# A change to a kernel

A Trainium2 kernel in raw Bass. Each change is traced through the code before it is run; then its result is given, and at the end why.

## The inputs

From the reference program:

~~~python
D_MODEL = 1024
BATCH = 1
SEQ = 512
DEPTH = 2
GRID_W = 64
CTX_LEN = 256
N_EVEN = (DEPTH + 1) // 2
N_ODD = DEPTH // 2
EPS = 1e-6
NA_HEADS = 8
NA_DH = 64
NA_W = NA_HEADS * NA_DH
NA_WIN_R = 8
NA_WIN_C = 16
DN_HEADS = 4
DN_DK = 128
DN_DV = 128
DN_QK_W = DN_HEADS * DN_DK
DN_W = DN_HEADS * DN_DV
DN_CONV_W = 2 * DN_QK_W + DN_W
DN_CONV = 5
DN_CHUNK = 64
MIX0_W = NA_W + DN_W
OFF_DN = 3 * NA_W
OFF_AB = OFF_DN + DN_CONV_W
OFF_Z = OFF_AB + 4 * DN_HEADS
IN0_W = OFF_Z + MIX0_W
HY_W = D_MODEL
HY_ORDER = 2
HY_DIRS = 2
HY_CONV = 3
HY_EMB = 33
HY_BANDS = (HY_EMB - 1) // 2
HY_FFN = 64
HY_TARGET = 1e-2
HY_DECAY_MIN = math.log(HY_TARGET) / 1.5
HY_DECAY_MAX = math.log(HY_TARGET) / 0.3
IN1_W = (HY_ORDER + 1) * HY_W + HY_W
N_MIXERS = 2
NORM_EPS = 1e-6
N_HEADS = 16
N_KV_HEADS = 4
HEAD_DIM = D_MODEL // N_HEADS
KV_GROUP = N_HEADS // N_KV_HEADS
Q_BLOCK = 128
ROPE_THETA = 10000.0
ROPE_PAIRS = HEAD_DIM // 4
RWKV_HEAD = 64
RWKV_HEADS = D_MODEL // RWKV_HEAD
def setup_inputs(seed=0):
    out = dict(first_inputs(seed))
    for name, value in second_inputs(seed + 1).items():
        if name != "x":
            out[name + "_2"] = value
    return out
def setup_inputs(seed=0):
    import zlib
    import numpy as np
    out = dict(_drawn_inputs(seed))
    spreads = {}
    factors = {'rwkv_k_k_2': 4.462, 'rwkv_ln_g_2': 4.603, 'rwkv_ln_b_2': 4.345}
    for name, (base, spread) in spreads.items():
        noise = np.random.default_rng([zlib.crc32(name.encode()), seed]).standard_normal(out[name].shape)
        drawn = base * np.exp(spread * noise) if base else spread * noise
        out[name] = jnp.asarray(drawn.astype(out[name].dtype))
    for name, factor in factors.items():
        out[name] = (out[name] * factor).astype(out[name].dtype)
    return out
~~~

## The kernel

This version passes the check below. Parts that the changes do not touch are left out, as marked.

~~~python
import math
from contextlib import ExitStack
import numpy as np
import concourse.bass as bass
from concourse import mybir
F32 = mybir.dt.float32
ALU = mybir.AluOpType
ACT = mybir.ActivationFunctionType
AX = mybir.AxisListType
ADD, SUB, MUL, MAX, MIN = ALU.add, ALU.subtract, ALU.mult, ALU.max, ALU.min
D = 1024
KT = 8
NX = 512
NC = 256
NT = NX + NC
RNG = ((0, NX), (NX, NC))
# ... lines 17 to 20 left out
MEM = 49100
class Sig:
    def __init__(self, sem, owner):
        self.sem, self.owner, self.n, self.count = sem, owner, 0, {}
    def up(self, *key, by=1):
        self.n += by
        self.count[key] = self.n
        if self.owner is not None:
            self.owner.last = (self.sem, self.n)
        return self.sem, by
    def at(self, *key):
        return self.sem, self.count.get(key, 0)
class Quiet:
    def then_inc(self, *_):
        return self
    def wait_ge(self, *_):
        return self
# ... lines 38 to 41 left out
    def activation(self, *_, **k):
        return self
    def tensor_tensor(self, *_, **k):
        return self
    def tensor_scalar(self, *_, **k):
        return self
    def scalar_tensor_tensor(self, *_, **k):
        return self
# ... lines 50 to 61 left out
    def dma_start(self, *_, **k):
        return self
# ... lines 64 to 66 left out
    def wait_ge(self, sem, value):
        assert value > 0 or isinstance(self.h, Quiet), (self.name, sem)
        if self.seen.get(id(sem), 0) < value:
            self.h.wait_ge(sem, value)
            self.seen[id(sem)] = value
# ... lines 72 to 74 left out
        self.mem = es.enter_context(nc.sbuf_tensor("mem", [128, MEM], F32))
# ... lines 76 to 90 left out
    def alloc(self, n):
        a = self.mem[:, self.top:self.top + n]
        self.top += n
        assert self.top <= MEM, self.top
        return a
    def a3(self, x, y):
        return self.alloc(x * y).rearrange("p (a b) -> p a b", b=y)
    def sig(self, name, owner=None):
        s = self.sigs.get(name)
        if s is None:
            s = self.sigs[name] = Sig(self.es.enter_context(self.nc.semaphore(name)), None)
        s.owner = self.eng[owner] if owner else None
        return s
    def fetch(self, view, src):
        self.ring.fetch(view, src)
    def take(self, view):
        return self.ring.take(view)
# ... lines 108 to 118 left out
        at, out = MEM - sum(sizes), []
# ... lines 120 to 124 left out
    def __init__(self, K, name, slots, tag=0):
        self.tag = tag
        self.K, self.name, self.slots, self.fetched, self.taken, self.spent_at = K, name, slots, 0, 0, {}
# ... lines 128 to 139 left out
        for sig, key in self.spent_at.get(n - m, ()):
            sp.wait_ge(*sig.at(*key))
        sp.h.dma_start(view(self.slots[self.slot(n)]), src).then_inc(*self.landed(n).up(self.tag, n, by=16))
    def take(self, view):
        n = self.taken
        self.taken += 1
        self.K.pe.wait_ge(*self.landed(n).at(self.tag, n))
        return n, view(self.slots[self.slot(n)])
# ... lines 148 to 168 left out
    for _ in weave(*streams):
# ... lines 170 to 214 left out
    P = np.zeros((128, 128))
# ... lines 216 to 229 left out
def C(K, n, j=None, w=128):
    o, n_ = CN[n]
    return K.cn[:, o:o + n_] if j is None else K.cn[:, o + j * w:o + (j + 1) * w]
def PVC(K, n, j=0, w=1):
    o, _ = PV[n]
# ... lines 235 to 237 left out
    o, _ = CN["eps"]
    return K.cn[:, o + i:o + i + 1]
def vacant(K, b):
    for sig, key in K.busy.get(b, ()):
        K.pe.wait_ge(*sig.at(*key))
def slabs(cols, mslab=2):
    nm = cols[1] // 128
    return [(cols[0] + m * 128, m, min(mslab, nm - m)) for m in range(0, nm, mslab)]
def linear_pe(K, tag, cols, act, ranges, banks, ev, beside=None, across=0):
    pe, lin, i = K.pe, K.sig("lin", "pe"), 0
    if across:
        (r0, rn), = ranges
# ... lines 250 to 274 left out
def linear_sp(K, w, cols, beside=None, tiles=2, skip=0):
    for c, m, n in slabs(cols)[skip:]:
        K.fetch(kn(n * 128), wsrc(w, c, n * 128))
        for _ in range(tiles if beside else 0):
            next(beside, None)
# ... lines 280 to 282 left out
        for ri, (r0, rn) in enumerate(ranges):
# ... lines 284 to 286 left out
ALL = tuple(range(8))
def setup(K):
    K.busy = {}
    K.cn = K.alloc(_cnn)
    K.pvt = K.alloc(_pvn)
    K.xall = K.alloc(KT * NT)
    K.xt = K.xall[:, 0:KT * NX].rearrange("p (k n) -> p k n", n=NX)
    K.xc = K.xall[:, KT * NX:KT * NT].rearrange("p (k n) -> p k n", n=NC)
    rows = K.alloc(1024)
    K.rows, K.rowmem = [rows[:, 0:512], rows[:, 512:1024]], rows[:, 0:512]
    K.csmem, K.spare = K.alloc(512), K.alloc(1)
    K.cs = {n: K.csmem[:, j * 256:j * 256 + 256].rearrange("p (a b) -> p a b", b=32) for j, n in enumerate(("c", "c2"))}
    K.mv = {n: K.a3(nt, 2) for n, (_, nt, _) in MODS.items()}
# ... lines 300 to 306 left out
    def act():
        for n in ("c", "c2"):
            K.act.wait_ge(*zero.at(n))
            K.act.h.activation(K.cs[n][:, :, 0:2], PVC(K, n, 0, 16).rearrange("p (a b) -> p a b", b=2), ACT.Silu).then_inc(*gate.up(n))
# ... lines 311 to 319 left out
def mod_stream(K, banks, bq, jobs, ring=None):
    ring = ring or K.ring
    if bq in banks:
        plan = [x for i in range(len(jobs)) for x in ((i, None), (None, i))]
    else:
        plan = [(i if i < len(jobs) else None, i - 1 if i else None) for i in range(len(jobs) + 1)]
# ... lines 326 to 328 left out
    bank = lambda i: banks[i % len(banks)]
# ... lines 330 to 367 left out
        for i, _ in plan:
# ... lines 369 to 376 left out
def modulated(K, name, i):
    return K.sig("mod_out", "dve").at(name, i * 8 + 4)
def scaled(K, name, i_sh, o):
    return (lambda k, ri: o[:, k, ri:ri + 1]), (lambda k, ri: K.mv[name][:, i_sh * 8 + k, ri:ri + 1])
def scales(K, name, i_sh, i_sc, g, o=None):
    mv, sc = K.mv[name], K.sig("scales", "dve")
# ... lines 383 to 389 left out
class Norm:
    def __init__(self, K, tag, src, ranges, ready, sq, acc, rs, banks, gain=None):
        self.K, self.tag, self.src, self.ready, self.sq, self.acc, self.rsb, self.banks = K, tag, src, ready, sq, acc, rs, banks
# ... lines 393 to 410 left out
        K, tag, sqs, pl, part = self.K, self.tag, self.sqs, self.pl, self.part
# ... lines 412 to 423 left out
    def sums(self):
        K, tag, sqs, sm, pl, part = self.K, self.tag, self.sqs, self.sm, self.pl, self.part
# ... lines 426 to 436 left out
        R = self.sets()[:len(self.R)]
# ... lines 438 to 443 left out
        K, tag = self.K, self.tag
        K.act.h.activation(q, ss, ACT.Ln, bias=E_(K, EPS6), scale=1.0 / D).then_inc(*self.rs.up(tag, *name, 0))
        K.act.wait_ge(*self.rs.at(tag, *name, 0))
        K.act.h.activation(q, q, ACT.Exp, scale=-0.5).then_inc(*self.rs.up(tag, *name, 1))
    def chain(self):
        K, tag, V, ml, q, r = self.K, self.tag, self.K.dve, self.ml, self.gain[3], self.rsb
# ... lines 450 to 460 left out
        r0, rn = self.R[ri][1]
        return self.rsb[:, r0:r0 + rn]
    def apply(self, dst, post, late=()):
        return apply_norm(self.K, self.tag, self.src, dst, [x for _, x in self.R], self.factors, post, late)
def apply_norm(K, tag, src, dst, ranges, factors, post, late, first=0):
    ml, out = K.sig("nrm_mul", "dve"), K.sig("nrm_out", "act")
    for sig, key in late:
        K.act.wait_ge(*sig.at(*key))
    for ri, (r0, rn) in sorted(enumerate(ranges), key=lambda x: x[0] != first):
# ... lines 470 to 482 left out
def XR(K, m, r0):
    return K.xt[:, m, :] if r0 == 0 else K.xc[:, m, :]
def residual(K, tag, name, gi, cols, ranges, banks, beside=None, ready=None):
    lin, ev = K.sig("lin", "pe"), K.sig("res", "dve")
    K.dve.wait_ge(*modulated(K, name, gi))
    for i, m, ri, r0, rn, p in linear_tiles(K, cols, ranges, banks):
# ... lines 489 to 493 left out
        K.dve.h.scalar_tensor_tensor(out=x, in0=p, scalar=K.mv[name][:, gi * 8 + m, ri:ri + 1], in1=x, op0=MUL, op1=ADD).then_inc(*ev.up(tag, i))
# ... lines 495 to 502 left out
    S = [m[:, i * 768:i * 768 + 768] for i in range(4)]
    return {"all": m, "S": [S[0:2], S[2:4]], "pt": [m[:, 3072:4608], m[:, 4608:6144]],
            "st": [[K.alloc(2) for _ in range(2)] for _ in range(4)]}
def attend(K, tag, pairs, R, ready, bias_in=None):
    jobs = [(p, t) for p in range(len(pairs)) for t in range(pairs[p].nqt)]
# ... lines 508 to 510 left out
    ex, pa, ov = (K.sig(f"at_{x}", "act") for x in ("exp", "copy2", "out"))
# ... lines 512 to 515 left out
    before = [sum(groups(j) for j in range(i)) for i in range(n)]
# ... lines 517 to 588 left out
        V = K.dve
# ... lines 590 to 635 left out
    def pool():
        for i in range(n):
            for o in range(2):
                w = R["S"][i % 2][o][:, 0:of(i).nt * 128]
                K.pool.wait_ge(*rc.at(tag, i, o))
                K.pool.h.tensor_scalar(w, w, stat(i, o, 1), None, MUL).then_inc(*nm.up(tag, i, o))
            yield
        yield
        yield
    first = [next(j for j in range(n) if jobs[j][0] == p) for p in range(len(pairs))]
# ... lines 646 to 648 left out
    I = K.ins
    mark0 = K.top
    K.id64 = K.alloc(64)
# ... lines 652 to 654 left out
    ot = K.a3(KT, NX)
# ... lines 656 to 658 left out
    mem = ot.rearrange("p k n -> p (k n)")
# ... lines 660 to 663 left out
    for _ in range(3):
# ... lines 665 to 674 left out
    K.top = mark1
    deltanet(K, ht, hap, ot)
    K.fence()
    K.top = mark1
    n = even_out(K, hap, ot)
    K.fence()
    K.top = mark0
    return n
def neighbourhood(K, ht, hap, ot):
    I, W = K.ins, K.ins["e_w_in"]
    qT, kT, vt = K.a3(4, NX), K.a3(4, NT), K.a3(6, 512)
    R = attention_memory(K)
# ... lines 687 to 690 left out
    lin, ea, ev = K.sig("lin", "pe"), K.sig("qk_copy", "act"), K.sig("v_copy", "dve")
# ... lines 692 to 694 left out
    col = lambda ap: ap.rearrange("p (c r) -> p c r", r=8)
# ... lines 696 to 710 left out
        for i, m, ri, r0, rn, p in linear_tiles(K, (0, 512), RNG[:1], ALL):
# ... lines 712 to 714 left out
        for i, m, ri, r0, rn, p in linear_tiles(K, (512, 512), RNG, ALL):
# ... lines 716 to 739 left out
    def result(p, ps):
        dst = by_col(ot[:, p, :])
        return [(dst[:, 8:64, :], col(ps[:, 0:448])), (dst[:, 0:8, :], col(ps[:, 448:512]))]
# ... lines 743 to 745 left out
    at_pe, at_dve, at_act, at_pool, first = attend(K, "na", pairs, R, [(ea, ("nk", 7)), (ev, ("nv", 11))], lambda p, o: (bad, (p, o)))
# ... lines 747 to 786 left out
def deltanet(K, ht, hap, ot):
    I, W = K.ins, K.ins["e_w_in"]
    qT, kT = K.a3(4, NX), K.a3(4, NT)
    kt, vt = K.a3(6, 512), K.a3(6, 512)
# ... lines 791 to 797 left out
    K.top = mark2
    delta_scan(K, ot, hap, qT, kT, kt, vt, G, BE, GC, EGC, E2, EGL)
def delta_inputs(K, ht, hap, qT, kT, kt, vt):
    W = K.ins["e_w_in"]
# ... lines 802 to 806 left out
    zero, lin, ones, tr = K.sig("dn_pad0", "pool"), K.sig("lin", "pe"), K.sig("dn_ones", "pe"), K.sig("dn_turn", "pe")
# ... lines 808 to 819 left out
    def pool():
        for i, s in enumerate(pad):
            K.pool.h.memset(s, 0.0).then_inc(*zero.up(i))
# ... lines 823 to 832 left out
    def sums(j):
        for ri, (r0, rn) in enumerate(ranges(j)):
            b = 4 + ri
            vacant(K, b)
            K.pe.wait_ge(*sil.at(j, 1))
            K.pe.h.matmul(K.ps[b][:, 0:rn], C(K, "ones"), sq[j % 3][:, r0:r0 + rn], start=True, stop=True).then_inc(*ones.up(j, ri))
            K.busy[b] = [(nrm, (j, ri))]
# ... lines 840 to 918 left out
def delta_gates(K, ht, G, BE, AB, T1, T2, ea, GC, EGC, GL, E2, EGL):
    W = K.ins["e_w_in"]
# ... lines 921 to 928 left out
        K.busy[4] = [(dv, ("ab",))]
# ... lines 930 to 941 left out
        K.act.h.activation(T2, T2, ACT.Exp, scale=-1.0).then_inc(*va.up("exp"))
        K.act.wait_ge(*va.at("exp"))
        K.act.h.activation(T2, T2, ACT.Ln, bias=E_(K, ONE)).then_inc(*va.up("ln"))
# ... lines 945 to 951 left out
        V = K.dve
# ... lines 953 to 977 left out
def delta_scan(K, ot, hap, qT, kT, kt, vt, G, BE, GC, EGC, E2, EGL):
    first = K.ring.fetched
# ... lines 980 to 987 left out
    S = K.rows
    gate, scl = K.sig("un_gate", "pool"), K.sig("un_scale", "pool")
    pr, ch = K.sig("un_prod", "pe"), K.sig("ch_prod", "pe")
# ... lines 991 to 995 left out
    on = lambda e: slice(64 * e, 64 * e + 64)
# ... lines 997 to 1010 left out
        K.busy[a] = [(ux, (d, i, "x"))] + ([(ex, (d, i, "qs"))] if x else [])
# ... lines 1012 to 1149 left out
    def product(bank, *terms):
        for h in range(4):
            ins = group(K.pe, K.ps[bank][:, HS[h]], [(l(h), r(h)) for l, r in terms])
        return ins
# ... lines 1154 to 1282 left out
    def pe():
        for h in range(4):
            vacant(K, h)
            K.pe.wait_ge(*sq.at(h, 0))
            K.pe.h.matmul(K.ps[h], C(K, "ones"), gm[h], start=True, stop=True).then_inc(*sm.up(h))
            K.busy[h] = [(sq, (h, 1))]
    def act():
        for sig, key in K.od_done:
            K.act.wait_ge(*sig.at(*key))
        for h in range(4):
            K.act.h.activation(gm[h], ot[:, 4 + h, :], ACT.Square).then_inc(*sq.up(h, 0))
        for h in range(4):
            K.act.wait_ge(*sm.at(h))
            K.act.h.activation(gm[h], K.ps[h], ACT.Ln, bias=E_(K, EPS6), scale=1.0 / 128).then_inc(*sq.up(h, 1))
            K.act.wait_ge(*sq.at(h, 1))
            K.act.h.activation(gm[h], gm[h], ACT.Exp, scale=-0.5).then_inc(*sq.up(h, 2))
    def dve():
        for h in range(4):
            K.dve.wait_ge(*sq.at(h, 2))
            K.dve.h.scalar_tensor_tensor(out=ot[:, 4 + h, :], in0=ot[:, 4 + h, :], scalar=PVC(K, "dn_g"), in1=gm[h], op0=MUL, op1=MUL).then_inc(*gn.up(h))
# ... lines 1303 to 1306 left out
def gate_and_out(K, tag, wz, zcols, wo, src, sil, mod, mods=None, banks=ALL, m0=0, ready=None):
    zs, zm, lin = K.sig("z_silu", "act"), K.sig("z_mul", "dve"), K.sig("lin", "pe")
# ... lines 1309 to 1313 left out
    def pe():
        linear_pe(K, tag + "z", zcols, hap, RNG[:1], banks, zs, m_pe)
        linear_pe(K, tag + "o", (0, 1024), gated, RNG[:1], banks, K.sig("res", "dve"), m_pe)
    def act():
        for i, m, ri, r0, rn, p in linear_tiles(K, zcols, RNG[:1], banks):
            K.act.wait_ge(*lin.at(tag + "z", i))
            if i >= 2:
                K.act.wait_ge(*zm.at(tag, m0 + i - 2))
            K.act.h.activation(sil[i % 2], p, ACT.Silu).then_inc(*zs.up(tag + "z", i))
    def dve():
        for i in range(8 - m0):
            K.dve.wait_ge(*zs.at(tag + "z", i))
            if ready:
                K.dve.wait_ge(*ready.at(i))
            K.dve.h.tensor_tensor(src[:, m0 + i, :], src[:, m0 + i, :], sil[i % 2], MUL).then_inc(*zm.up(tag, m0 + i))
            if m_dve:
                next(m_dve, None)
        if x_ready:
            K.dve.wait_ge(*x_ready[0].at(*x_ready[1]))
# ... lines 1333 to 1345 left out
def even_out(K, hap, ot):
    I = K.ins
# ... lines 1348 to 1363 left out
    done = residual(K, "eo", "e_mod_b", 2, (0, 1024), RNG[:1], ALL[:7], rest)
# ... lines 1365 to 1418 left out
    def pe(self, l):
        K = self.K
        vacant(K, l)
        for s in self.ld:
            K.pe.wait_ge(*s.at())
        if l:
            K.pe.wait_ge(*self.sa.at(0))
        K.pe.h.matmul(K.ps[l][0:64, :], self.w[l], self.src[l], start=True, stop=True).then_inc(*self.ff.up(l))
        K.busy[l] = [(self.sn, (l, 0))]
    def dve(self, l):
        K = self.K
        f, b = (PVC(K, f"{n}{l + 1}")[0:64, :] for n in "fb")
        K.dve.wait_ge(*self.ff.at(l))
        sine_dve(K, l, self.dst[l], K.ps[l][0:64, :], f, b, self.tmp[l])
    def act(self, l):
        self.K.act.wait_ge(*self.sn.at(l, 5))
        self.K.act.h.activation(self.dst[l], self.dst[l], ACT.Sin).then_inc(*self.sa.up(l))
def hyena(K, norm):
    I = K.ins
# ... lines 1438 to 1450 left out
    mix = long_convolutions(K, ht, yo, F, Fi, Fh, K.h2, xs, sq, hap, lf)
    K.act.wait_ge(*mix[0].at(*mix[1]))
    gate_and_out(K, "h", I["o_w_in"], (3072, 1024), I["o_w_out"], yo, sq, (hap, None))
    done = residual(K, "ho", "o_mod_b", 2, (0, 1024), RNG[:1], ALL)
# ... lines 1455 to 1467 left out
def long_convolutions(K, ht, yo, F, Fi, Fh, h2, xs, sq, hap, lf):
    I, wi = K.ins, K.ins["o_w_in"]
    G, Y = K.a3(8, 512), K.a3(8, 512)
# ... lines 1471 to 1475 left out
    half = [K.alloc(256) for _ in range(2)]
# ... lines 1477 to 1482 left out
    w3, ss, lin, gm, tu, fw, iv = (K.sig(n, "pe") for n in ("hy_w3", "hy_ss", "lin", "hy_G", "hy_turn", "hy_fwd", "hy_inv"))
# ... lines 1484 to 1491 left out
    order = {}
# ... lines 1493 to 1656 left out
    def dve():
        V = K.dve
        for it, hf, o in rounds:
# ... lines 1660 to 1684 left out
            for f in range(4):
                pa, pb = K.ps[2 * (f % 2)], K.ps[2 * (f % 2) + 1]
                gr, gi = G[:, f, :], G[:, 4 + f, :]
# ... lines 1688 to 1730 left out
class Seven:
    def __init__(self, K, tag, i, kt, w, mem, operand, out, bank):
        self.K, self.key, self.kt, self.w, self.operand, self.out, self.bank = K, (tag, i), kt, w, operand, out, bank
# ... lines 1734 to 1740 stand in the diff
    def take(self):
        self.n, s = self.K.take(lambda b: b[:, 0:self.kt * 512].rearrange("p (k n) -> p k n", n=256))
        s = s.rearrange("p (j h) n -> p j h n", h=2)
        self.a = lambda r, h: s[:, :, h - 1, r * 128 - 128:r * 128]
    def product(self, n):
        K, key = self.K, self.key
        vacant(K, self.bank[n])
        if n in (1, 2, 4):
            lhs = self.a(*{1: (1, 1), 2: (1, 2), 4: (2, 2)}[n])
        else:
            lhs = self.S[{5: 0, 6: 1, 7: 2, 3: 3}[n]]
            K.pe.wait_ge(*self.sm.at(key, n))
        group(K.pe, self.ps[n], ((lhs[:, j, :], self.operand(n, j)) for j in range(self.kt)), self.kt).then_inc(*self.pr.up(key, n))
        K.busy[self.bank[n]] = [(self.cp, (key,)) if n == 1 else (self.ou, (key, {2: "11", 3: "12", 4: "21", 5: "22", 6: "u2", 7: "u3"}[n]))]
        if n == 4:
            K.ring.spent(self.n, self.pr, key, 4)
    def sums(self):
# ... lines 1758 to 1765 stand in the diff
        P.h.tensor_tensor(S[1], S[0], a(1, 1), SUB).then_inc(*sm.up(key, 6))
        P.wait_ge(*sm.at(key, 6))
        P.h.tensor_tensor(S[3], a(1, 2), S[1], SUB).then_inc(*sm.up(key, 3))
    def first(self):
        K, key = self.K, self.key
        K.act.wait_ge(*self.pr.at(key, 1))
        if self.before:
            K.act.wait_ge(*self.ou.at(self.before, "u2"))
        K.act.h.activation(self.p1, self.ps[1], ACT.Copy).then_inc(*self.cp.up(key))
    def result(self, name):
# ... lines 1776 to 1780 left out
        if name == "12":
            V.wait_ge(*pr.at(key, 6))
            V.h.tensor_tensor(self.u2, self.p1, ps[6], ADD).then_inc(*ou.up(key, "u2"))
            V.wait_ge(*ou.at(key, "u2"))
            V.h.tensor_tensor(out["12"], self.u2, ps[5], ADD).then_inc(*ou.up(key, "u4"))
            V.wait_ge(*ou.at(key, "u4"))
            V.h.tensor_tensor(out["12"], out["12"], ps[3], ADD).then_inc(*ou.up(key, "12"))
        if name == "22":
            V.wait_ge(*pr.at(key, 7))
            V.h.tensor_tensor(self.u3, self.u2, ps[7], ADD).then_inc(*ou.up(key, "u3"))
            V.wait_ge(*ou.at(key, "u3"))
            V.h.tensor_tensor(out["22"], self.u3, ps[5], ADD).then_inc(*ou.up(key, "22"))
        if name == "21":
            V.wait_ge(*pr.at(key, 4))
            V.h.tensor_tensor(out["21"], self.u3, ps[4], ADD).then_inc(*ou.up(key, "21"))
SEVEN = (1, 2, 3, 5, 6, 7, 4)
# ... lines 1797 to 1802 stand in the diff
    name, tag = f"mod_b{l}", f"ff{l}"
    total = ranges[-1][0] + ranges[-1][1]
    w = total // 2
    ht = K.a3(KT, total)
    four = lambda: K.a3(4, w)
    ht1, ht2, ht4 = four(), four(), four()
    hd = {n: four() for n in (1, 2, 3, 4, 5, 6, 7)}
    mem = {"S": [K.alloc(2048) for _ in range(2)], "p1": [K.alloc(w) for _ in range(2)], "u2": K.alloc(w), "u3": K.alloc(w)}
    tmp = {n: K.alloc(w) for n in RESULTS}
    sg0 = K.top
    sg = {n: K.alloc(w) for n in RESULTS}
# ... lines 1814 to 1816 left out
    nrm, sv, pr = K.sig("nrm_out", "act"), K.sig("sv_out", "dve"), K.sig("sv_prod", "pe")
    tp, td = K.sig("ff_tpool", "pool"), K.sig("ff_tdve", "dve")
    sil, hid, res = K.sig("ff_silu", "act"), K.sig("ff_hid", "dve"), K.sig("res", "dve")
    half = lambda k, h: ht[:, k, h * w:h * w + w]
    def up_operand(n, j):
# ... lines 1822 to 1829 left out
        return {4: ht4[:, j, :], 5: ht1[:, j, :], 6: ht2[:, j, :], 7: half(2 * j, 1)}[n]
    def hidden_operand(c):
        def operand(n, j):
            if n in (1, 2, 3):
                K.pe.wait_ge(*hid.at(tag, c, j, {1: "11", 2: "21", 3: "22"}[n]))
            else:
                K.pe.wait_ge(*tp.at(tag, c, j, n))
            return hd[n][:, j, :]
        return operand
    chunks = [range(0, 4), range(4, 8), range(8, 11)]
    plan = []
    for c, pairs in enumerate(chunks):
# ... lines 1842 to 1857 stand in the diff
            if n == 1:
                u.take()
            u.product(n)
    def act():
        for i, (kind, c, j, m, u) in enumerate(units):
            if i != 1:
                u.first()
            if i == 0:
                units[1][4].first()
            if kind == "g":
                for n in RESULTS:
                    K.act.wait_ge(*sv.at(u.key, n))
                    K.act.h.activation(sg[n], sg[n], ACT.Silu).then_inc(*sil.up(tag, m, n))
    def sums():
# ... lines 1872 to 1881 left out
        for i, (kind, c, j, m, u) in enumerate(units):
            if i + 1 < len(units):
                units[i + 1][4].sums()
            if kind == "u":
                b11, b21, b22, t4, t1, t2, b12 = (hd[n][:, j, :] for n in (1, 2, 3, 4, 5, 6, 7))
# ... lines 1887 to 1890 left out
                P.h.tensor_tensor(t1, b12, b11, SUB).then_inc(*tp.up(tag, c, j, 5))
                P.wait_ge(*hid.at(tag, c, j, "22"))
                P.wait_ge(*tp.at(tag, c, j, 5))
                P.h.tensor_tensor(t2, b22, t1, SUB).then_inc(*tp.up(tag, c, j, 6))
                P.h.tensor_tensor(b12, b22, b12, SUB).then_inc(*tp.up(tag, c, j, 7))
# ... lines 1896 to 1908 stand in the diff
            V.wait_ge(*tp.at(tag, "h", j, 6))
            V.h.tensor_tensor(half(2 * j, 1), half(2 * j + 1, 1), half(2 * j, 1), SUB).then_inc(*td.up(tag, "h", j, 7))
            V.h.tensor_tensor(ht4[:, j, :], half(2 * j + 1, 0), ht2[:, j, :], SUB).then_inc(*td.up(tag, "h", j, 4))
        V.wait_ge(*modulated(K, name, 5))
        for i, (kind, c, j, m, u) in enumerate(units):
            if kind == "u" and c:
                V.wait_ge(*pr.at(last(c - 1).key, 4))
            for n in RESULTS:
                u.result(n)
                if kind == "u":
                    V.wait_ge(*sv.at(u.key, n))
                    V.wait_ge(*sil.at(tag, m, n))
# ... lines 1921 to 1927 stand in the diff
            if kind == "d":
                K.fetch(lambda b, n=j: b[:, 0:n * 512].rearrange("p (k n) -> p k n", n=256), wsrc(rows(c, j), m * 256, 256))
            else:
                K.fetch(kn(256), wsrc(wg if kind == "g" else wu, m * 256, 256))
    pe()
    act()
# ... lines 1934 to 1941 stand in the diff
    n.stats()
    K.fence()
    K.top = mark
    return n
def attention(K, nx, nc):
    I = K.ins
    mark1 = K.top
    ht = K.a3(KT, NT)
    ot = ht
    qT, kT, vt = K.a3(KT, NT), K.a3(2, NT), K.a3(6, 256)
    cos, sin = K.alloc(512), K.alloc(512)
    lr = [K.sig("ld_cos"), K.sig("ld_sin")]
    for s, dst, src in zip(lr, (cos, sin), ("cosT", "sinT")):
        K.act.h.dma_start(dst, I[src]).then_inc(*s.up(by=16))
# ... lines 1956 to 1971 left out
    R = attention_memory(K)
    pairs = []
    for p in range(8):
        for b, nt in ((0, 6), (512, 2)):
# ... lines 1976 to 1979 left out
            pairs.append(Pair(nt, nqt, lambda o, t, p=p, b=b: qT[64 * o:64 * o + 64, p, b + t * 128:b + t * 128 + 128], keys,
                              lambda o, t, k, p=p, b=b: vt[:, b // 128 + k, (p // 4 * 2 + o) * 64:(p // 4 * 2 + o) * 64 + 64],
# ... lines 1982 to 2000 stand in the diff
    K.fence()
    K.top = mark1
    return ffn(K, 0, RNG, n)
def attention_inputs(K, ht, qT, kT, vt, cos, sin, lr, hap):
    I = K.ins
    sq, rs, bb, cc = ([K.alloc(512) for _ in range(2)] for _ in range(4))
    lin, sm, rp = K.sig("lin", "pe"), K.sig("qk_sum", "pe"), K.sig("qk_rope", "pe")
    va, vc, rt, rc, ra = K.sig("qk_sq", "act"), K.sig("qk_nrm", "dve"), K.sig("qk_rot", "dve"), K.sig("qk_cos", "pool"), K.sig("qk_add", "pool")
    vcp = K.sig("v_copy", "dve")
    tiles = [(t, m, ri, r0, rn) for t, mt in (("q", 8), ("k", 2)) for m in range(mt) for ri, (r0, rn) in ((1, RNG[1]), (0, RNG[0]))]
# ... lines 2011 to 2085 left out
    def pool():
        K.pool.wait_ge(*lr[0].at())
        for i in range(1, n, 2):
            K.pool.wait_ge(*vc.at(i))
            if i >= 4:
                K.pool.wait_ge(*ra.at(i - 4))
            K.pool.h.tensor_tensor(cc[i // 2 % 2], bb[i // 2 % 2], cos, MUL).then_inc(*rc.up(i))
            K.pool.wait_ge(*rt.at(i))
            K.pool.wait_ge(*rc.at(i))
            K.pool.h.tensor_tensor(dst(i), dst(i), cc[i // 2 % 2], ADD).then_inc(*ra.up(i))
# ... lines 2096 to 2106 left out
def rwkv(K, norm):
# ... lines 2108 to 2118 left out
    lx, res = K.sig("ld_x"), K.sig("res", "dve")
    yo = K.yo
    K.ring.lend([(yo_done, (6,))], [(yo_done, (7,))], [(yo_done, (7,))])
    def ready(k, r0, rn):
# ... lines 2123 to 2125 left out
    wo = slabs((0, 1024))
# ... lines 2127 to 2131 left out
    done = residual(K, "ro", "mod_b1", 2, (0, 1024), RNG[:1], ALL)
# ... lines 2133 to 2137 left out
    n = ffn(K, 1, RNG[:1], n)
    ot = K.a3(KT, NX)
    n.apply(lambda k, r0, rn: ot[:, k, :], lambda k, ri, d: K.act.h.activation(d, d, ACT.Copy, scale=PVC(K, "final_g", k)))
    st = K.sig("st_out")
    for k in range(KT):
        K.sp.wait_ge(*K.sig("nrm_out", "act").at("m1", 0, k))
        K.sp.h.dma_start(K.ins["out"][:, k, :], ot[:, k, :]).then_inc(*st.up(k, by=16))
    K.sp.wait_ge(*st.at(KT - 1))
# ... lines 2146 to 2152 stand in the diff
    lin, out, sp_ = K.sig("lin", "pe"), K.sig("pj_out", "act"), K.sig("spill")
    st = [K.sig(f"st_rkv{i}") for i in range(4)]
    mixes = [mix1, K.xall.rearrange("p (k n) -> p k n", n=NT)]
# ... lines 2156 to 2162 stand in the diff
            e.wait_ge(*nrm.at("m0", ri, k))
            e.h.tensor_tensor(xx[:, k, a + 1:z - 1], u[:, k, a:z - 2], u[:, k, a + 2:z], ADD).then_inc(*sig.up(k, r0, 0))
            e.h.tensor_copy(xx[:, k, a:a + 1], u[:, k, a + 1:a + 2]).then_inc(*sig.up(k, r0, 1))
            e.h.tensor_copy(xx[:, k, z - 1:z], u[:, k, z - 2:z - 1]).then_inc(*sig.up(k, r0, 2))
    def lerp(n, k):
        _, j, _, _, rngs, _ = jobs[n]
        w = rngs[-1][0] + rngs[-1][1]
        K.dve.h.scalar_tensor_tensor(out=mixes[n % 2][:, k, 0:w], in0=xx[:, k, 0:w], scalar=PVC(K, "mix", j * 8 + k), in1=u[:, k, 0:w], op0=MUL, op1=ADD).then_inc(*lp.up(j, k))
    def normed(k, q):
        for ri, (r0, rn) in enumerate(RNG):
            K.dve.h.tensor_tensor(u[:, k, r0:r0 + rn], norm.src(k, r0, rn), q[ri], MUL).then_inc(*nml.up("m0", ri, k))
    def dve():
        q = [norm.factors(K.dve, ri) for ri in range(2)]
        normed(0, q)
        for k in range(KT):
            if k + 1 < KT:
                normed(k + 1, q)
            if k % 2 == 0:
                neighbours(K.dve, shd, k)
            K.dve.wait_ge(*(shp if k % 2 else shd).at(k, NX, 2))
            K.dve.h.scalar_tensor_tensor(out=xx[:, k, :], in0=xx[:, k, :], scalar=0.5, in1=u[:, k, :], op0=MUL, op1=SUB).then_inc(*shd.up("xx", k))
            K.dve.wait_ge(*shd.at("xx", k))
            lerp(0, k)
# ... lines 2186 to 2196 stand in the diff
            linear_pe(K, tag, (0, cols), mixed, rngs, ALL, out, across=0 if n else 3)
    def act():
        t = 0
        K.act.wait_ge(*tsc[0].at(*tsc[1]))
        for k in range(KT):
            for ri, (r0, rn) in enumerate(RNG):
# ... lines 2203 to 2220 stand in the diff
        for tag, j, w, cols, rngs, _ in jobs:
# ... lines 2222 to 2231 stand in the diff
        self.K, self.key, self.before, self.R, self.lane, self.d = K, key, before, R, lane, d
        self.lraw, self.np, self.n, self.id64 = lraw, np_, np_ * 128, id64
        self.mk, self.pr = K.sig(f"inv_mask{lane}", "pool"), K.sig(f"inv_prod{lane}", "pe")
# ... lines 2235 to 2277 left out
    def dve(self, b):
        K, key, n = self.K, self.key, self.np
        U = self.R["U"]
        K.dve.wait_ge(*self.pr.at(key, "t"))
        K.dve.h.tensor_tensor(m3(U[:, 0:self.n]), bm(self.id64, 2 * n), m3(K.ps[b + 1][:, 0:self.n]), SUB).then_inc(*self.u.up(key, 0))
        yield
        for l in range(1, 6):
            yield
            K.dve.wait_ge(*self.pr.at(key, "u", l))
            K.dve.wait_ge(*self.u.at(key, l - 1))
            K.dve.h.tensor_tensor(split(U, n), split(U, n), both(K, b, n), SUB).then_inc(*self.u.up(key, l))
            yield
    def act(self, b):
        K, key, n = self.K, self.key, self.np
        yield
        for l in range(1, 6):
            K.act.wait_ge(*self.pr.at(key, "v", l))
            K.act.h.activation(self.R["T"][:, 0:self.n], K.ps[b + 2][:, 0:self.n], ACT.Copy).then_inc(*self.cp.up(key, "T", l))
            K.act.wait_ge(*self.pr.at(key, "p", l))
            K.act.h.activation(split(self.R["P"], n), both(K, b, n), ACT.Copy).then_inc(*self.cp.up(key, "P", l))
            yield
            yield
    def done(self):
        return self.u, (self.key, 5)
# ... lines 2302 to 2331 left out
class Scan:
    def __init__(self, K, hw, ha, hg, id64):
# ... lines 2334 to 2348 left out
        for d in range(2):
            L = {"kr": sc(2 * NT), "kd": sc(NT), "b": sc(NT), "kk": sc(1024), "lr": sc(1024)}
# ... lines 2351 to 2489 left out
    def front_dve(self, hp):
# ... lines 2491 to 2508 left out
        for d in range(2):
            L = self.lane[d]
# ... lines 2511 to 2543 left out
    def front_pool(self, hp):
# ... lines 2545 to 2548 left out
        for d in range(2):
            L = self.lane[d]
# ... lines 2551 to 2569 left out
    def inverse(self, hp, d, x):
        K, L = self.K, self.lane[d]
        key, n = ("rw", hp, d, x), PAIRS[1 - x][1]
        before = ("rw", hp, d, 0) if x else ("rw", hp - 1, d, 1) if hp else None
        return Inverse64(K, key, before, L, d, d, m3(L["L"][:, 0:n * 128]), n, self.id64)
    def work_pe(self, hp, d):
        K, fd, fg, fa, wp, wa, wd = self.K, self.fd, self.fg, self.fa, self.wp, self.wa, self.wd
        L, P, b = self.lane[d], K.pe, 3 * d
        for x in range(2):
# ... lines 2579 to 2581 left out
            nb, rk = chunky(L["lr"], 0, 128), chunky(L["lr"], 0, 128, 64)
# ... lines 2583 to 2596 left out
            if x:
                keys = L["kr"].rearrange("p (a n) -> p a n", n=NT)
                P.wait_ge(*fd.at(hp, d, "rt"))
                wide = by_rows(K, b, "chunks", 128, 0, 128)
# ... lines 2601 to 2676 left out
    def work_dve(self, hp, d):
# ... lines 2678 to 2681 left out
        for x in range(2):
# ... lines 2683 to 2706 left out
            cols = slice(p0 * 128, p0 * 128 + w)
# ... lines 2708 to 2712 left out
            wide = wc[:, 2 * p0:2 * (p0 + n)].rearrange("p (i e) -> p e i", e=2).unsqueeze(3).broadcast_to([128, 2, n, 64])
# ... lines 2714 to 2840 left out
    def finish_pool(self, hp):
        K, wd, sg = self.K, self.wd, self.sg
        G = K.pool
# ... lines 2844 to 2864 left out
def col(v):
# ... lines 2866 to 2928 left out
def head_weights(i):
    o = np.zeros((8, 128, 384), np.float32)
    def cols(w):
# ... lines 2932 to 2954 left out
def kernel(**inputs):
# ... lines 2956 to 2963 left out
    spill = nc.dram_tensor("spill", (128, 8, 512), F32).ap()
# ... lines 2965 to 2970 left out
~~~

## The check

Each version is built for the chip and then run in the instruction-level simulator with its race detector on. The run must end, and the outputs must be finite and agree with the reference within bounds. A version can fail by a data race, a semaphore race, a deadlock, NaN or inf, wrong values, a read of memory that it has not written, or a refusal by the build. The simulator fills memory that was never written with NaN and refuses most reads of bytes that still belong to an earlier tile.

## Change 1, to the kernel above

~~~diff
--- before.py
+++ after.py
@@ -1734,7 +1734,8 @@
         p = i % 2
         self.ps = {n: K.ps[b][:, 0:w] for n, b in bank.items()}
         self.before = (tag, i - 2) if i >= 2 else None
-        self.S = [mem["S"][p][:, n * 512:n * 512 + kt * 128].rearrange("p (j n) -> p j n", n=128) for n in range(4)]
+        self.S_free = (tag, i - len(mem["S"])) if i >= len(mem["S"]) else None
+        self.S = [mem["S"][i % len(mem["S"])][:, n * 512:n * 512 + kt * 128].rearrange("p (j n) -> p j n", n=128) for n in range(4)]
         self.p1, self.u2, self.u3 = mem["p1"][p][:, 0:w], mem["u2"][:, 0:w], mem["u3"][:, 0:w]
         self.pr, self.sm = K.sig("sv_prod", "pe"), K.sig("sv_sum", "pool")
         self.cp, self.ou = K.sig("sv_first", "act"), K.sig("sv_out", "dve")
@@ -1758,8 +1759,8 @@
         K, key, S, P, sm = self.K, self.key, self.S, self.K.pool, self.sm
         a = self.a
         P.wait_ge(*K.ring.landed(self.n).at(K.ring.tag, self.n))
-        if self.before:
-            P.wait_ge(*self.pr.at(self.before, 4))
+        if self.S_free:
+            P.wait_ge(*self.pr.at(self.S_free, 7))
         P.h.tensor_tensor(S[0], a(2, 1), a(2, 2), ADD).then_inc(*sm.up(key, 5))
         P.h.tensor_tensor(S[2], a(1, 1), a(2, 1), SUB).then_inc(*sm.up(key, 7))
         P.wait_ge(*sm.at(key, 5))
@@ -1797,6 +1798,55 @@
 RESULTS = ("11", "12", "22", "21")
 def seven_order(n):
     return [(i, p) for p in (1, 2) for i in range(2)] + [(i, p) for i in range(2) for p in SEVEN[2:]] + [(i, p) for i in range(2, n) for p in SEVEN]
+def seven_banks(order, n):
+    bank = [{} for _ in range(n)]
+    for q, (i, p) in enumerate(order):
+        bank[i][p] = q % 8
+    return bank
+def halves(ranges):
+    w = (ranges[-1][0] + ranges[-1][1]) // 2
+    return [[(ri, max(h * w - r0, 0), max(r0 - h * w, 0), min(r0 + rn, h * w + w) - max(r0, h * w)) for ri, (r0, rn) in enumerate(ranges) if r0 < h * w + w and r0 + rn > h * w] for h in range(2)]
+def added(K, key, name, col, m, ranges, h, src):
+    res = K.sig("res", "dve")
+    for ri, x0, at, n in halves(ranges)[h]:
+        x = XR(K, m, ranges[ri][0])[:, x0:x0 + n]
+        K.dve.h.scalar_tensor_tensor(out=x, in0=src[:, at:at + n], scalar=K.mv[name][:, col + m, ri:ri + 1], in1=x, op0=MUL, op1=ADD).then_inc(*res.up(*key, m, h, ri))
+    res.count[(*key, m, h)] = res.n
+def added_last(*key):
+    return lambda K: (lambda ri, k: (K.sig("res", "dve"), (*key, k, 0 if k % 2 and ri == 0 else 1)))
+def out_by_sevens(K, tag, name, gi, w, ranges, operand, mem, out, turns, ready):
+    width = (ranges[-1][0] + ranges[-1][1]) // 2
+    order = seven_order(4)
+    units = [Seven(K, tag, i, 4, width, mem, operand, out, b) for i, b in enumerate(seven_banks(order, 4))]
+    sv = K.sig("sv_out", "dve")
+    def pe():
+        for i, n in order:
+            if n == 1:
+                units[i].take()
+            units[i].product(n)
+    def act():
+        for u in units:
+            u.first()
+    def pool():
+        units[0].sums()
+        turns()
+        for u in units[1:]:
+            u.sums()
+    def dve():
+        K.dve.wait_ge(*modulated(K, name, gi))
+        for sig, key in ready:
+            K.dve.wait_ge(*sig.at(*key))
+        for i, u in enumerate(units):
+            for n in RESULTS:
+                u.result(n)
+                K.dve.wait_ge(*sv.at(u.key, n))
+                added(K, (tag,), name, gi * 8, 2 * i + int(n[0]) - 1, ranges, int(n[1]) - 1, out[n])
+    pe()
+    act()
+    pool()
+    dve()
+    linear_sp(K, w, (0, 1024))
+    return added_last(tag)(K)
 def ffn(K, l, ranges, norm):
     I = K.ins
     mark = K.top
@@ -1842,16 +1892,13 @@
         plan += [(kind, c, j, m) for j, m in enumerate(pairs) for kind in "gu"]
         plan += [("d", c, len(pairs), m) for m in range(4)]
     order = seven_order(len(plan))
-    bank = [{} for _ in plan]
-    for q, (i, n) in enumerate(order):
-        bank[i][n] = q % 8
+    bank = seven_banks(order, len(plan))
     units = []
     for i, (kind, c, j, m) in enumerate(plan):
         kt, operand = (j, hidden_operand(c)) if kind == "d" else (4, up_operand)
         out = {"g": sg, "u": {"11": hd[1][:, j % 4, :], "12": hd[7][:, j % 4, :], "21": hd[2][:, j % 4, :], "22": hd[3][:, j % 4, :]}, "d": tmp}[kind]
         units.append((kind, c, j, m, Seven(K, tag, i, kt, w, mem, operand, out, bank[i])))
     last = lambda c: units[sum(2 * len(p) + 4 for p in chunks[:c + 1]) - 1][4]
-    spans = [[(ri, max(h * w - r0, 0), max(r0 - h * w, 0), min(r0 + rn, h * w + w) - max(r0, h * w)) for ri, (r0, rn) in enumerate(ranges) if r0 < h * w + w and r0 + rn > h * w] for h in range(2)]
     def pe():
         for i, n in order:
             u = units[i][4]
@@ -1896,13 +1943,6 @@
                 P.wait_ge(*hid.at(tag, c, j, "21"))
                 P.wait_ge(*tp.at(tag, c, j, 6))
                 P.h.tensor_tensor(t4, b21, t2, SUB).then_inc(*tp.up(tag, c, j, 4))
-    def added(u, c, m, r, h, src):
-        for ri, x0, at, n in spans[h]:
-            x = XR(K, 2 * m + r, ranges[ri][0])[:, x0:x0 + n]
-            if c:
-                K.dve.wait_ge(*res.at(tag, c - 1, 2 * m + r, h, ri))
-            K.dve.h.scalar_tensor_tensor(out=x, in0=src[:, at:at + n], scalar=K.mv[name][:, 40 + 2 * m + r, ri:ri + 1], in1=x, op0=MUL, op1=ADD).then_inc(*res.up(tag, c, 2 * m + r, h, ri))
-        res.count[(tag, c, 2 * m + r, h)] = res.n
     def dve():
         V = K.dve
         for j in range(4):
@@ -1921,7 +1961,10 @@
                     V.h.tensor_tensor(u.out[n], sg[n], u.out[n], MUL).then_inc(*hid.up(tag, c, j, n))
                 if kind == "d":
                     V.wait_ge(*sv.at(u.key, n))
-                    added(u, c, m, int(n[0]) - 1, int(n[1]) - 1, tmp[n])
+                    r, h = int(n[0]) - 1, int(n[1]) - 1
+                    if c:
+                        V.wait_ge(*res.at(tag, c - 1, 2 * m + r, h))
+                    added(K, (tag, c), name, 40, 2 * m + r, ranges, h, tmp[n])
     def sp():
         rows = lambda c, n: wd[c * 1024:c * 1024 + n * 256, :]
         for kind, c, j, m, u in units:
@@ -1934,8 +1977,7 @@
     sums()
     dve()
     sp()
-    def done(ri, k):
-        return res, (tag, 2, k, 0 if k % 2 and ri == 0 else 1)
+    done = added_last(tag, 2)(K)
     sgm = K.mem[:, sg0:sg0 + 2 * total]
     acc, rs = K.tail(total, total)
     n = Norm(K, f"m{l}", xt_ap(K), ranges, done, (sgm[:, 0:total], sgm[:, total:2 * total]), acc, rs, (0, 1))
@@ -1982,19 +2024,37 @@
                               lambda ps, p=p, b=b, nqt=nqt: [(ot[:, p, b:b + nqt * 128], ps[:, 0:nqt * 128])]))
     at_pe, at_dve, at_act, at_pool, _ = attend(K, "at", pairs, R, [])
     mod_pe, mod_dve, mod_sp = mod_stream(K, (7,), 7, mod_jobs(("mod_b0", 24, 48), ("mod_b1", 0, 48)))
-    res = K.sig("res", "dve")
     run(at_pe(), mod_pe())
     run(at_dve(), mod_dve())
     run(at_act())
     run(at_pool())
     run(mod_sp())
     ov = K.sig("at_out", "act")
-    def attended(k, r0, rn):
-        K.pe.wait_ge(*ov.at("at", 2 * k + (1 if r0 else 0)))
-        return ot[:, k, r0:r0 + rn]
-    linear_pe(K, "ao", (0, 1024), attended, RNG, ALL, res)
-    done = residual(K, "ao", "mod_b0", 2, (0, 1024), RNG, ALL, None, lambda k: (K.sig("nrm_out", "act"), ("f1", 0, k)))
-    linear_sp(K, I["wo"], (0, 1024))
+    four = [[qT.rearrange("p k n -> p (k n)")[:, 1536 * j + 384 * i:1536 * j + 384 * i + 384] for i in range(4)] for j in range(4)]
+    mem = {"S": [K.alloc(2048) for _ in range(2)], "p1": [four[0][3], four[1][3]], "u2": four[2][3], "u3": four[3][3]}
+    out = {n: K.alloc(384) for n in RESULTS}
+    tp = K.sig("ao_turn", "pool")
+    half = lambda k, h: ot[:, k, 384 * h:384 * h + 384]
+    def attended(n, j):
+        if n <= 3:
+            K.pe.wait_ge(*ov.at("at", 2 * (2 * j + (n > 1)) + (n == 3)))
+            return half(2 * j + (n > 1), n == 3)
+        K.pe.wait_ge(*tp.at(j, n))
+        return half(2 * j, 1) if n == 7 else four[j][{5: 0, 6: 1, 4: 2}[n]]
+    def turns():
+        P = K.pool
+        for j in range(4):
+            t1, t2, t4, _ = four[j]
+            a11, a12, a21, a22 = half(2 * j, 0), half(2 * j, 1), half(2 * j + 1, 0), half(2 * j + 1, 1)
+            for i in range(4):
+                P.wait_ge(*ov.at("at", 4 * j + i))
+            P.h.tensor_tensor(t1, a12, a11, SUB).then_inc(*tp.up(j, 5))
+            P.wait_ge(*tp.at(j, 5))
+            P.h.tensor_tensor(t2, a22, t1, SUB).then_inc(*tp.up(j, 6))
+            P.h.tensor_tensor(a12, a22, a12, SUB).then_inc(*tp.up(j, 7))
+            P.wait_ge(*tp.at(j, 6))
+            P.h.tensor_tensor(t4, a21, t2, SUB).then_inc(*tp.up(j, 4))
+    done = out_by_sevens(K, "ao", "mod_b0", 2, I["wo"], RNG, attended, mem, out, turns, [(K.sig("nrm_out", "act"), ("f1", 0, KT - 1))])
     *sq, acc, rs = K.tail(768, 768, 768, 768)
     n = Norm(K, "ff0", xt_ap(K), RNG, done, sq, acc, rs, (0, 1))
     n.stats()
@@ -2146,7 +2206,9 @@
 def rwkv_inputs(K, hw, ha, hg, norm):
     I = K.ins
     u, xx, mix1 = K.a3(KT, NT), K.a3(KT, NT), K.a3(KT, NT)
-    stage = [K.alloc(512) for _ in range(4)]
+    stage = K.alloc(3072)
+    t1, t2, t4 = K.a3(4, 384), K.a3(4, 384), K.a3(4, 384)
+    mem = {"S": [K.alloc(2048)], "p1": [r[:, 0:384] for r in K.rows], "u2": K.alloc(384), "u3": K.alloc(384)}
     A, B, tsc = scales(K, "mod_b1", 0, 1, "n1g1")
     nml, nrm, post = K.sig("nrm_mul", "dve"), K.sig("nrm_out", "act"), modulate(K, A, B)
     shd, shp, lp = K.sig("sh_dve", "dve"), K.sig("sh_pool", "pool"), K.sig("lerp", "dve")
@@ -2156,7 +2218,22 @@
     W = I["rwkv_wrkv_2"]
     jobs = [("rr", 0, W[0], 1024, RNG[:1], 0), ("rk", 2, W[1], 1024, RNG, 512), ("rv", 3, W[2], 1024, RNG, 1280),
             ("rw", 1, I["w1"], 128, RNG, (hw, ACT.Tanh)), ("ra", 4, I["a1"], 128, RNG, (ha, ACT.Copy)), ("rg", 5, I["g1"], 128, RNG[:1], (hg, ACT.Sigmoid))]
-    count = lambda job: job[3] // 128 * len(job[4])
+    sevens = ("rk", "rv")
+    order = seven_order(4)
+    half = lambda n, k, h: mixes[n % 2][:, k, 384 * h:384 * h + 384]
+    tp, pr, sv = K.sig("pj_turn", "pool"), K.sig("sv_prod", "pe"), K.sig("sv_out", "dve")
+    wide = [{n: stage[:, 1536 * p + 384 * i:1536 * p + 384 * i + 384] for i, n in enumerate(RESULTS)} for p in range(2)]
+    def operand(n, p, j):
+        _, mix, *_ = jobs[n]
+        if p <= 3:
+            K.pe.wait_ge(*lp.at(mix, 2 * j + (p > 1)))
+            return half(n, 2 * j + (p > 1), p == 3)
+        K.pe.wait_ge(*tp.at(n, j, p))
+        return half(n, 2 * j, 1) if p == 7 else {5: t1, 6: t2, 4: t4}[p][:, j, :]
+    units = {n: [Seven(K, jobs[n][0], i, 4, 384, mem, lambda p, j, n=n: operand(n, p, j), wide[i % 2], b) for i, b in enumerate(seven_banks(order, 4))] for n in (1, 2)}
+    def over(n):
+        tag, _, _, cols, rngs, _ = jobs[n]
+        return (pr, (units[n][3].key, 4)) if n in units else (lin, (tag, cols // 128 * len(rngs) - 1))
     def neighbours(e, sig, k):
         for ri, (r0, rn) in enumerate(RNG):
             a, z = r0, r0 + rn
@@ -2186,11 +2263,50 @@
         K.dve.wait_ge(*sp_.at())
         for n in range(1, 6):
             if n >= 2:
-                K.dve.wait_ge(*lin.at(jobs[n - 2][0], count(jobs[n - 2]) - 1))
+                sig, key = over(n - 2)
+                K.dve.wait_ge(*sig.at(*key))
             for k in range(KT):
                 lerp(n, k)
+            if n - 1 in units:
+                results(n - 1)
+    def results(n):
+        for i, unit in enumerate(units[n]):
+            for x, name in enumerate(RESULTS):
+                t = 8 + 16 * (n - 1) + 4 * i + x
+                for b in (4, 5, 6, 7) if t == 8 else (t - 4,) if t >= 12 else ():
+                    K.dve.wait_ge(*st[b % 4].at(b))
+                unit.result(name)
+    def pool():
+        for k in range(1, KT, 2):
+            neighbours(K.pool, shp, k)
+        P = K.pool
+        for n in units:
+            if n > 1:
+                P.wait_ge(*pr.at(units[n - 1][3].key, 7))
+            for i, unit in enumerate(units[n]):
+                unit.sums()
+                if i:
+                    continue
+                if n > 1:
+                    sig, key = over(n - 1)
+                    P.wait_ge(*sig.at(*key))
+                for j in range(4):
+                    P.wait_ge(*lp.at(jobs[n][1], 2 * j))
+                    P.h.tensor_tensor(t1[:, j, :], half(n, 2 * j, 1), half(n, 2 * j, 0), SUB).then_inc(*tp.up(n, j, 5))
+                    P.wait_ge(*tp.at(n, j, 5))
+                    P.wait_ge(*lp.at(jobs[n][1], 2 * j + 1))
+                    P.h.tensor_tensor(t2[:, j, :], half(n, 2 * j + 1, 1), t1[:, j, :], SUB).then_inc(*tp.up(n, j, 6))
+                    P.h.tensor_tensor(half(n, 2 * j, 1), half(n, 2 * j + 1, 1), half(n, 2 * j, 1), SUB).then_inc(*tp.up(n, j, 7))
+                    P.wait_ge(*tp.at(n, j, 6))
+                    P.h.tensor_tensor(t4[:, j, :], half(n, 2 * j + 1, 0), t2[:, j, :], SUB).then_inc(*tp.up(n, j, 4))
     def pe():
         for n, (tag, j, _, cols, rngs, _) in enumerate(jobs):
+            if n in units:
+                for i, p in order:
+                    if p == 1:
+                        units[n][i].take()
+                    units[n][i].product(p)
+                continue
             def mixed(k, r0, rn):
                 K.pe.wait_ge(*lp.at(j, k))
                 return mixes[n % 2][:, k, r0:r0 + rn]
@@ -2203,18 +2319,27 @@
                 K.act.wait_ge(*nml.at("m0", ri, k))
                 post(k, ri, u[:, k, r0:r0 + rn]).then_inc(*nrm.up("m0", ri, k))
         K.act.h.dma_start(K.spill, K.xt).then_inc(*sp_.up(by=16))
-        for tag, j, _, cols, rngs, to in jobs:
+        for n, (tag, j, _, cols, rngs, to) in enumerate(jobs):
+            if n in units:
+                for i, unit in enumerate(units[n]):
+                    unit.first()
+                    for x in RESULTS:
+                        K.act.wait_ge(*sv.at(unit.key, x))
+                        at = to + 384 * (int(x[1]) - 1)
+                        K.act.h.dma_start(K.rkv[2 * i + int(x[0]) - 1][:, at:at + 384], unit.out[x]).then_inc(*st[t % 4].up(t, by=16))
+                        t += 1
+                continue
             for i, m, ri, r0, rn, p in linear_tiles(K, (0, cols), rngs, ALL):
                 K.act.wait_ge(*lin.at(tag, i))
                 if cols == 128:
                     K.act.h.activation(to[0][:, r0:r0 + rn], p, to[1]).then_inc(*out.up(tag, i))
                     continue
-                s = st[t % 4]
                 if t >= 4:
-                    K.act.wait_ge(*s.at(t - 4))
-                K.act.h.activation(stage[t % 4][:, 0:rn], p, ACT.Copy).then_inc(*out.up(tag, i))
+                    K.act.wait_ge(*st[t % 4].at(t - 4))
+                buf = stage[:, t % 4 * 512:t % 4 * 512 + rn]
+                K.act.h.activation(buf, p, ACT.Copy).then_inc(*out.up(tag, i))
                 K.act.wait_ge(*out.at(tag, i))
-                K.act.h.dma_start(K.rkv[m][:, to + r0:to + r0 + rn], stage[t % 4][:, 0:rn]).then_inc(*s.up(t, by=16))
+                K.act.h.dma_start(K.rkv[m][:, to + r0:to + r0 + rn], buf).then_inc(*st[t % 4].up(t, by=16))
                 t += 1
         return t
     def sp(t):
@@ -2222,10 +2347,9 @@
             linear_sp(K, w, (0, cols))
         for i in range(t - 4, t):
             K.sp.wait_ge(*st[i % 4].at(i))
+    pe()
     dve()
-    for k in range(1, KT, 2):
-        neighbours(K.pool, shp, k)
-    pe()
+    pool()
     sp(act())
 class Inverse64:
     def __init__(self, K, key, before, R, lane, d, lraw, np_, id64):
~~~

### Trace

1. Inventory, in diff order.
- `Seven.__init__`: S indexed by `i % len(mem["S"])`; new `S_free`.
- `Seven.sums`: the pool waits on `sv_prod` (S_free, 7) instead of (before, 4).
- New helpers `seven_banks`, `halves`, `added`, `added_last`, `out_by_sevens`.
- `ffn`: uses the helpers; the per-`ri` wait becomes a per-half wait.
- `attention`: the `wo` product goes by sevens, scratch `four` lies in qT, S and `out` are new, semaphore `ao_turn`.
- `rwkv_inputs`: `stage` is 3072 wide, t1/t2/t4, one S, p1 in `K.rows`; rk and rv by sevens; semaphore `pj_turn`; new `over`, `results`, `pool`; calls reordered with `pe()` first.

2. Does product 7 free S? `product` reads S for 5, 6, 7 and 3; 1, 2 and 4 read the ring slot. `SEVEN = (1, 2, 3, 5, 6, 7, 4)` puts 7 last of the four. The Trainium skill says matmuls start and complete in program order, so pr(.., 7) covers 3, 5 and 6. The slot is still released by `K.ring.spent(self.n, self.pr, key, 4)`, and product 4 follows products that waited on the pool's sums. The weaker wait suffices for two S buffers and for one.

3. `halves(RNG)`: w = 384. h=0 gives (ri 0, x0 0, at 0, n 384). h=1 gives (0, 384, 0, 128) and (1, 0, 128, 256). All 768 columns are covered once. For RNG[:1], w = 256: (0,0,0,256) and (0,256,0,256). `res.count[(*key, m, h)] = res.n` is the last increment of the half, so the new ffn wait is no weaker. RESULTS order 11, 12, 22, 21 makes h=0 last for odd rows, which `0 if k % 2 and ri == 0 else 1` names; ri 1 lies wholly in h=1.

4. Attention operands. Winograd needs b11, b21, b22 for 1, 2, 3. `half(2 * j + (n > 1), n == 3)` gives those. Half 1 spans pairs 2k and 2k+1 yet waits only on 2k+1; `at_out` is raised by ACT alone, a strict FIFO, so the later count covers the earlier. `turns`: t1 = b12-b11, t2 = b22-t1, a12 = b22-b12, t4 = b21-t2. With `out["21"] = u3 + ps[4]` the sign of t4 is right. The in-place a12 write follows a wait on (j,5), so t1's read is over; products 1 to 3 never read a12, and product 7 waits tp(j,7).

5. May `four` overwrite qT while scores still read it? four[j] is flat 1536j..1536j+1536, qT rows 2j and 2j+1. The pool waits `ov.at("at", 4 * j + i)` for i 0..3, exactly these two heads' four pairs. p1 is four[0][3] and four[1][3], rows 1 and 3; ACT writes it after product 1, whose j=3 operand waited pair 12. u2 (row 5) and u3 (row 7) follow products 6 and 7, which need tp(3,..), hence pair 15. The region is dead by then.

6. PSUM for four units: unit 0 p1 bank 0, unit 1 p1 bank 1, p2 banks 2 and 3, unit 0's 3,5,6,7 banks 4..7, then 4 in bank 0 after cp of unit 0. Unit 1: 3 in bank 1 (cp of unit 1), 5 in bank 2 (unit 0 "11"), 6 in bank 3 (unit 1 "11", needing products 1 and 2 and, on DVE, unit 0's four results before it), 7 in bank 4 (unit 0 "12"), 4 in bank 5 (unit 0 "22"). Each freeing result needs products issued earlier. ACT takes units in order; in rk it does unit 1's `first()` only after sv of unit 0, which depends on nothing behind bank 1. No cycle appears.

7. rwkv stage buffers. rr gives t 0..7. rk gives 8..23 and rv 24..39, and `8 + 16 * (n - 1) + 4 * i + x` matches ACT's counter. At t=8 DVE waits 4..7, so all of rr's stage is free, including slot 3 (1536..2048), which wide[1] overlaps. At t=12 it waits 8; at t=24, 20; wide[i % 2] was last read at t-8, covered by t-4 on the same semaphore. DMA t is issued after sv of t, itself after DVE's wait on t-4, so two DMAs never share one `st` in flight. `sp` waits 36..39. Destinations: 512+384h and 1280+384h, row 2i+r, the old layout.

8. Mix buffers. n=2: DVE waits rr's last lin, lerps into mixes[0], then runs results(1). n=3: waits rk's unit 3 product 4, lerps into mixes[1], then results(2). The pool's in-place writes of mixes[1] precede products 7 and 4 through tp. n=4 waits rv. results(1) comes before the wait on rk's end, so PE can drain banks. t1/t2/t4 reuse for rv waits `over(1)`; S reuse waits product 7 of rk's unit 3.

9. p1, u2, u3 across rk and rv: `before` is None for rv unit 0, but ACT already waited every sv of rk unit 3, which follows unit 2's u2. u2 and u3 belong to DVE; later waits on the same `sv_out` cover earlier reads before the next write.

10. The call order: `sums` needs `self.a`, set by `take()` in `pe()`; `pe()` now runs before `pool()`. Forward counts use `count.get(key, 0)` with the assert skipped for `Quiet`. The earlier code also names later counts, as `dve()` waiting on `lin` before `pe()` shows, so the order is admissible. Take order 0,1,2,3 matches the four slabs of `linear_sp`.

11. Residual in attention: the per-k f1 wait becomes one on KT-1, which is stronger. Is `modulated` kept? Yes, at the head of `dve`.

12. Space. Attention adds 4096+1536 words; its visible allocations are 6144·2+1536+1536+1024+~6160+5632, about 28200, plus a tail of 3072, near 31250. ffn's visible use is 30208 plus tail 1536, 31744. `rwkv_inputs` takes 28928, plus hw/ha/hg (about 2048 by their ranges): near 31000, against ffn's 30208. The norm's `rs` sits in the last 768 words, which these allocations might reach. The base total and the caller's allocations are left out, so this stays open without support for a fault.

13. Weighing. Waits, banks, indices and algebra close in every printed place. The riskiest new access is `four` written over qT, closed by `P.wait_ge(*ov.at("at", 4 * j + i))`. The remaining doubt is space near the tail in `rwkv_inputs`, whose total cannot be formed. The forecast is that the version passes.

Verdict before the run: it passes the check (chance of passing: 77 in 100).

### Result

The version passed the check. It also gave the right result on a Trainium2 chip.

## Why change 1 passed

A near version failed with a semaphore race:

~~~text
SemaphoreRace: DVE (I-15779) waits for semaphore $230 st_rkv0 >= 48, which can be met by Activation (I-16147) (incremented it to 48) and also by Activation (I-16157) (incremented it to 64): on hardware the wait may pass after either.
~~~

From that version to this one:

~~~diff
--- before.py
+++ after.py
@@ -2274,5 +2274,5 @@
             for x, name in enumerate(RESULTS):
                 t = 8 + 16 * (n - 1) + 4 * i + x
-                for b in (4, 5, 6, 7) if t == 8 else (t - 8,) if t >= 16 else ():
+                for b in (4, 5, 6, 7) if t == 8 else (t - 4,) if t >= 12 else ():
                     K.dve.wait_ge(*st[b % 4].at(b))
                 unit.result(name)
@@ -2282,4 +2282,6 @@
         P = K.pool
         for n in units:
+            if n > 1:
+                P.wait_ge(*pr.at(units[n - 1][3].key, 7))
             for i, unit in enumerate(units[n]):
                 unit.sums()
@@ -2333,11 +2335,10 @@
                     K.act.h.activation(to[0][:, r0:r0 + rn], p, to[1]).then_inc(*out.up(tag, i))
                     continue
-                s = st[t % 4]
                 if t >= 4:
-                    K.act.wait_ge(*s.at(t - 4))
+                    K.act.wait_ge(*st[t % 4].at(t - 4))
                 buf = stage[:, t % 4 * 512:t % 4 * 512 + rn]
                 K.act.h.activation(buf, p, ACT.Copy).then_inc(*out.up(tag, i))
                 K.act.wait_ge(*out.at(tag, i))
-                K.act.h.dma_start(K.rkv[m][:, to + r0:to + r0 + rn], buf).then_inc(*s.up(t, by=16))
+                K.act.h.dma_start(K.rkv[m][:, to + r0:to + r0 + rn], buf).then_inc(*st[t % 4].up(t, by=16))
                 t += 1
         return t
~~~

The place most easily broken is the reuse of `st`. In `rk` and `rv` ACT issues its output DMAs without waiting on `st`, so the order of DMAs t-4 and t, both on `st[t % 4]`, rests on DVE alone. `results` has `(t - 4,) if t >= 12` and, at t = 8, waits for 4 to 7. DVE computes result t only after DMA t-4 is complete, and ACT issues DMA t only after `K.act.wait_ge(*sv.at(unit.key, x))`. One DMA per semaphore is therefore in flight.

The near version waited `(t - 8,) if t >= 16`. That is enough for the bytes, since `wide[i % 2]` comes round after 8 stores, but not for the semaphore. On `st_rkv0`, DMAs 0, 4, 8 and 12 bring the count to 16, 32, 48 and 64. At t = 16 DVE waits for 48 while DMA 12 may already be in flight. The message names two Activation increments, to 48 and to 64: likely the DMAs of t = 8 and t = 12.

The rule comes from the message. The Trainium skill's DMA page agrees: two DMAs in flight on one semaphore can fill each other's count, because each of up to 16 engines adds its own 1. The near version on a chip: not run.

The trace in hindsight. The forecast was right. Step 7 decided it: it saw that "two DMAs never share one `st` in flight" and named DVE's wait on t-4, which the near version lacked. The other wait that the repair adds, the pool's on product 7 of `rk`'s unit 3 before `rv` rewrites the single S, is not what the message reports; step 8 named it. Its counts hold: t 0..7, 8..23, 24..39, last waits 36..39.

Step 5 is false in "these two heads' four pairs": `four[j]` covers two rows of qT, and each row holds two 64-wide heads, so the four pairs serve four heads. The waits are still the right ones.

Step 12 left space and the tail open because allocations were left out; its sums of 30208 and 28928 recount. The pass settles that doubt.

To carry over. When a change moves the pacing of DMAs that rotate over a few semaphores, check, for each count that is waited for, that later DMAs on the same semaphore are issued only after the DMAs it counts have completed, even where the buffer itself is reused later than that.
